# A change to a kernel

A Trainium2 kernel in Tile. Each change is traced through the code before it is run; then its result is given, and at the end why.

## The inputs

From the reference program:

~~~python
D_MODEL = 1024
BATCH = 1
SEQ = 1024
DEPTH = 1
DEC_BATCH = 8
DEC_SEQ = 4
PAST_LEN = 256
PAGE_SIZE = 128
HEAD_DIM = 64
H_A = 8
BRANCHES = ((128, 1), (512, 4), (2048, 16))
MAX_WINDOW = 2048
ATT_BLOCK = 128
H_B = 4
DK_B = 32
DV_B = 64
GATE_RANK = 16
GATE_TAU = 16.0
H_C = 4
DK_C = 32
DV_C = 64
LA_CHUNK = 16
W_A = H_A * HEAD_DIM
QK_B = H_B * DK_B
V_B = H_B * DV_B
QK_C = H_C * DK_C
V_C = H_C * DV_C
MIX_WIDTH = W_A + V_B + V_C
D_IN = 3 * W_A + 2 * QK_B + 2 * V_B + GATE_RANK + 2 * QK_C + 2 * V_C
N_KEYS = 128
N_EXPERTS = N_KEYS * N_KEYS
PEER_HEADS = 8
PEER_DKEY = 256
PEER_TOPK = 16
PEER_BLOCK = 128
NORM_EPS = 1e-6
kernel_name = "hymba_dilated_gla_retnet_peer_step"
_drawn_inputs = setup_inputs
def setup_inputs(seed: int = 0) -> dict:
    key = jax.random.key(seed)
    ks = jax.random.split(key, 18)
    f32 = jnp.float32
    w_buf = min(MAX_WINDOW, PAST_LEN)
    nrm = lambda k, shape, s: jax.random.normal(k, shape, f32) * s
    return {
        "x_prompt": nrm(ks[0], (BATCH, SEQ, D_MODEL), 1.0),
        "x_sample": nrm(ks[1], (DEC_BATCH, DEC_SEQ, D_MODEL), 1.0),
        "cache_kv_win": nrm(ks[2], (DEPTH, DEC_BATCH, w_buf, 2, H_A, HEAD_DIM), 1.0),
        "state_gla": nrm(ks[3], (DEPTH, DEC_BATCH, H_B, DK_B, DV_B), 1.0),
        "state_ret": nrm(ks[4], (DEPTH, DEC_BATCH, H_C, DK_C, DV_C), 1.0),
        "w_in": nrm(ks[5], (DEPTH, D_MODEL, D_IN), D_MODEL ** -0.5),
        "w_gate2": nrm(ks[6], (DEPTH, GATE_RANK, QK_B), GATE_RANK ** -0.5),
        "b_gate": nrm(ks[7], (DEPTH, QK_B), 0.1),
        "g_gla": 1.0 + nrm(ks[8], (DEPTH, DV_B), 0.01),
        "w_out": nrm(ks[9], (DEPTH, MIX_WIDTH, D_MODEL), MIX_WIDTH ** -0.5),
        "g_mix": 1.0 + nrm(ks[10], (DEPTH, D_MODEL), 0.01),
        "g_ffn": 1.0 + nrm(ks[11], (DEPTH, D_MODEL), 0.01),
        "w_pq": nrm(ks[12], (DEPTH, D_MODEL, PEER_HEADS * PEER_DKEY), D_MODEL ** -0.5),
        "sub_keys": nrm(ks[13], (DEPTH, 2, N_KEYS, PEER_DKEY // 2), (PEER_DKEY // 2) ** -0.5),
        "u_tab": nrm(ks[14], (DEPTH, N_EXPERTS, D_MODEL), D_MODEL ** -0.5),
        "v_tab": nrm(ks[15], (DEPTH, N_EXPERTS, D_MODEL), (PEER_HEADS * PEER_TOPK) ** -0.5),
        "g_final": 1.0 + nrm(ks[16], (D_MODEL,), 0.01),
    }
def setup_inputs(seed=0):
    import zlib
    import numpy as np
    out = dict(_drawn_inputs(seed))
    spreads = {}
    factors = {'g_gla': 143.758,
     'g_mix': 3.876,
     'g_ffn': 199.761,
     'g_final': 186.154,
     'cache_kv_win': 4.227}
    for name, (base, spread) in spreads.items():
        noise = np.random.default_rng([zlib.crc32(name.encode()), seed]).standard_normal(out[name].shape)
        drawn = base * np.exp(spread * noise) if base else spread * noise
        out[name] = __import__('jax').numpy.asarray(drawn.astype(out[name].dtype))
    for name, factor in factors.items():
        out[name] = (out[name] * factor).astype(out[name].dtype)
    return out
~~~

## The kernel

This version passes the check below. Parts that the changes do not touch are left out, as marked.

~~~python
import math
from contextlib import ExitStack
import numpy as np
import concourse.bass as bass
import concourse.tile as tile
from concourse import mybir
F32 = mybir.dt.float32
F32R = mybir.dt.float32r
BF = mybir.dt.bfloat16
I32 = mybir.dt.int32
U32 = mybir.dt.uint32
U16 = mybir.dt.uint16
U8 = mybir.dt.uint8
AF = mybir.ActivationFunctionType
OP = mybir.AluOpType
AX = mybir.AxisListType
PSUM = bass.MemoryType.PSUM
DRAM = bass.MemoryType.DRAM
D = 1024
NP = 1024
NS = 32
NT = NP + NS
EPS = 1e-6
NEG = -1e30
NCAND = 80
GROUPS = [[0], [1, 2], [3, 4], [5, 8], [6, 7]]
ORD = "nkgbq"
ORD0 = "gkqbvo"
ATT0 = 100
DENSE = [2, 3, 4, 5]
TD = sum(32 if t == 8 else 128 for t in DENSE)
TB = 8
EG = 4
EC = 8
PSG = (6, 7)
ATB = 4
NBB = 3
WB = 3
GB = 6
LOW = 10**6
LIN = 2
RB = 4
UB = 3
AB = 1
SCP = -200
O1B = 4
STB = 2
SCB = 1
DP = 3000
DLY = 1
ATTP = 1000
def shape_consts():
# ... lines 53 to 57 left out
    L = np.zeros((128, 9, 128), f)
    L[:, 0] = tp <= tt
    pm = np.zeros((128, 7, 64), np.int32)
    for s in range(7):
        H = 1 << s
# ... lines 63 to 74 left out
    same = a // 4 == b // 4
# ... lines 76 to 95 left out
    def bias(dist):
        cnt = ((dist <= 128).astype(int) + ((dist <= 512) & (dist % 4 == 0))
               + ((dist <= 2048) & (dist % 16 == 0)))
        cnt = np.where(dist >= 0, cnt, 0)
        lc = np.where(cnt > 0, np.log(np.maximum(cnt, 1)), NEG)
        return np.stack([np.where(cnt > 0, -s * dist + lc, NEG) for s in slopes])
# ... lines 102 to 104 left out
    row = np.arange(128)
# ... lines 106 to 109 left out
    for half in range(2):
# ... lines 111 to 117 left out
    for half in range(2):
# ... lines 119 to 124 left out
def build(tc, I, O):
    nc = tc.nc
    ctx = ExitStack()
    V, S, G, PE, SP = nc.vector, nc.scalar, nc.gpsimd, nc.tensor, nc.sync
    mctx = ExitStack()
    con = ctx.enter_context(tc.tile_pool(name="con", bufs=1))
    dr = ctx.enter_context(tc.tile_pool(name="dr", bufs=1, space=DRAM))
    gat = ctx.enter_context(tc.tile_pool(name="gat", bufs=1))
    t4p = {k: mctx.enter_context(tc.tile_pool(name="t_" + k, bufs=1)) for k in ("at", "kv", "nb")}
    big = mctx.enter_context(tc.tile_pool(name="big", bufs=1))
    wp = mctx.enter_context(tc.tile_pool(name="wp", bufs=1))
    t4p["na"] = mctx.enter_context(tc.tile_pool(name="t_na", bufs=1))
    mc = mctx.enter_context(tc.tile_pool(name="mc", bufs=1))
    t4p["st"] = mctx.enter_context(tc.tile_pool(name="t_st", bufs=1))
    sm = mctx.enter_context(tc.tile_pool(name="sm", bufs=1))
    t4p["tk"] = mctx.enter_context(tc.tile_pool(name="t_tk", bufs=1))
    ps = mctx.enter_context(tc.tile_pool(name="ps", bufs=1, space=PSUM))
    loads = []
    def cload(name, shape, src=None, pool=mc):
        x = pool.tile(shape, F32, name="c_" + name)
        loads.append(lambda: SP.dma_start(x, I[name] if src is None else src))
        return x
    def bcast(ap, n):
        return bass.AP(tensor=ap.tensor, offset=ap.offset, ap=[[0, 128], [1, n]])
    ident = cload("ident", [128, 128], pool=con)
    ggla = cload("g_gla", [128, 64], src=bcast(I["g_gla"], 64))
    lmat = cload("lmat", [128, 9 * 128])
    pmask = mc.tile([128, 7 * 64], U8, name="pmask")
    dmat = cload("dmat", [128, 512])
# ... lines 154 to 159 left out
    iota16 = con.tile([128, 256], BF, name="iota16")
    iota16v = iota16.rearrange("p (a k) -> p a k", k=16)
    mhalf = con.tile([128, 4], F32, name="mhalf")
    V.memset(mhalf, -0.5)
    x1d = dr.tile([NT, D], F32, name="x1d")
    h2d = dr.tile([NT, D], F32, name="h2d")
    h2Td = dr.tile([128, 8, TD], F32, name="h2Td")
    gsd = dr.tile([TD // TB, 128, 128 * TB], F32, name="gsd")
    gbT = mc.tile([17, 256], F32, name="gbT")
    G.memset(gbT, 1.0)
    sbd = {}
    for nm in ("gla", "ret"):
        sbd[nm] = mc.tile([128, 256], F32, name="sbd_" + nm)
        G.memset(sbd[nm], 0.0)
    def pj():
        return ps.tile([128, 512], F32, name="pj", bufs=2)
    def tq():
        return ps.tile([128, 512], F32, name="tq", bufs=2)
    def sp_():
        return ps.tile([128, 512], F32, name="s", bufs=2)
    def scr_():
        return ps.tile([128, 512], F32, name="scr", bufs=1) if SCB == 1 else pj()
    def sct_():
        return ps.tile([128, 512], F32, name="sct", bufs=SCB)
    def t4(n, tag, bufs):
        x = t4p[tag].tile([128, 1024], F32, name=tag, bufs=bufs)
        return x[:, :n]
    def na(n=1024):
        return t4(n, "na", 4)
    def nb(n=1024):
        return t4(n, "nb", NBB)
    def ta(n=1024):
        return t4(n, "at", ATB)
    def tkv(n=1024):
        return t4(n, "kv", 3)
    def tt(n=1024):
        return t4(n, "tk", 3)
    def consts():
        for f in loads:
            f()
        x0 = nb(256)
        SP.dma_start(x0, I["iota16"])
        V.tensor_copy(iota16, x0)
        x0 = nb(448).bitcast(I32)
        SP.dma_start(x0, I["pmask"])
        V.tensor_copy(pmask, x0)
    def small(shape, dt=F32, name="sm", bufs=4):
        return sm.tile(shape, dt, name=name, bufs=bufs)
    def rstd_of(ss, n, nm):
        r = con.tile([128, 1], F32, name="rs" + nm, bufs=4)
        V.tensor_scalar(ss[:n], ss[:n], EPS, None, op0=OP.add)
        G.tensor_tensor(r[:n], ss[:n], mhalf[:n, :1], op=OP.pow)
        return r
    def rms(x, n, nm, junk):
        ss = con.tile([128, 1], F32, name="ss" + nm, bufs=4)
        S.activation(junk[:n], x, AF.Square, scale=1.0 / 32.0, accum_out=ss[:n])
        return rstd_of(ss, n, nm)
    def rows(t):
        return (NP, NS) if t == 8 else (t * 128, 128)
    def transpose_to(dst, c0, src, n):
        for half in range(2):
            p = pj()
            for k in range(4):
                kt = half * 4 + k
                sx = src[half][:n, k * 128:(k + 1) * 128] if isinstance(src, tuple) else src[:n, kt * 128:(kt + 1) * 128]
                PE.transpose(p[:, k * 128:k * 128 + n], sx, ident[:n, :n])
            S.activation(dst[:, half * 4:half * 4 + 4, c0:c0 + n],
                         p.rearrange("p (k t) -> p k t", t=128)[:, :, :n], AF.Copy)
    peer_q = []
    def f(x):
        return x.bitcast(F32)
# ... lines 231 to 234 left out
    def wtile(src):
        w = wp.tile([128, 1024], F32, name="w", bufs=WB)
        SP.dma_start(w, src)
        return w.rearrange("p (k m) -> p k m", k=8)
    def wn(src):
        r = []
        for q in range(2):
            w = wp.tile([128, 1024], F32, name="w", bufs=WB)
            SP.dma_start(w, src[:, q * 1024:(q + 1) * 1024])
            w = w.rearrange("p (k m) -> p k m", k=4)
            r += [w[:, k] for k in range(4)]
        return r
    class Grp:
        def __init__(self, tiles):
            self.tiles = tiles
            self.T = sum(rows(t)[1] for t in tiles)
            self.off, c = {}, 0
            for t in tiles:
                self.off[t] = c
                c += rows(t)[1]
            self.has_s = tiles[-1] == 8
            self.pt = [t for t in tiles if t < 8]
    def inproj(g):
        tiles, T, off, has_s, pt = g.tiles, g.T, g.off, g.has_s, g.pt
        TP = 128 * len(pt)
        hT = wp.tile([128, 8, T], F32, name="hT", bufs=2)
        gmix = na()
        for t in tiles:
            r0, n = rows(t)
            x = na()
            SP.dma_start(x[:n], I["x"][r0:r0 + n])
            if t == tiles[0]:
                SP.dma_start(gmix, bcast(I["g_mix"], D))
            if t == 0:
                consts()
# ... lines 270 to 273 left out
        qT = big.tile([128, 4, T], F32, name="qT", bufs=2)
        qk = big.tile([128, 4, T], F32, name="qk", bufs=2)
        def proj(w, m, evac):
            p = pj()
            for kt in range(8):
                PE.matmul(p[:m, :T], w[:, kt, :m], hT[:, kt], start=kt == 0, stop=kt == 7)
            evac(p, 0, T)
        def ev_q(pr):
            def f(p, a, b):
                S.activation(qT[:, pr, a:b], p[:, :b - a], AF.Copy, scale=0.125)
            return f
        def ev_k(pr):
            def f(p, a, b):
                k = na(b - a)
                V.tensor_copy(k, p[:, :b - a])
                e = min(b, TP)
                c = pt[0] * 128 + a
                SP.dma_start(O["kT"][pr * 128:(pr + 1) * 128, c:c + e - a], k[:, :e - a])
                if b > TP:
                    SP.dma_start(O["kT"][pr * 128:(pr + 1) * 128, NP:], k[:, TP - a:])
            return f
        def ev_b(i):
            sc = 32 ** -0.5 if i % 2 == 0 else 1.0
            def f(p, a, b):
                S.activation(qk[:, i, a:b], p[:, :b - a], AF.Copy, scale=sc)
            return f
        def ev_g(p, a, b):
            V.tensor_copy(gbT[:16, a:b], p[:16, :b - a])
        nt = len(tiles)
        vv = big.tile([128, nt, 512], F32, name="vv", bufs=2)
        vb, vcc = vv[:, :, :256], vv[:, :, 256:]
        sil = big.tile([128, nt, 512], F32, name="sil", bufs=2)
        def nat(c):
            w = wn(I["w_nat"][c])
            for i, t in enumerate(tiles):
                n = rows(t)[1]
                p = pj()
                for kt in range(8):
                    PE.matmul(p[:n, :256], hT[:, kt, off[t]:off[t] + n], w[kt], start=kt == 0, stop=kt == 7)
                if c < 2:
                    vt = na(256)
                    S.activation(vt[:n], p[:n, :256], AF.Copy)
                    r0 = rows(t)[0]
                    SP.dma_start(O["v"][r0:r0 + n, c * 256:(c + 1) * 256], vt[:n])
                elif c in (2, 4):
                    S.activation((vb if c == 2 else vcc)[:n, i, :], p[:n, :256], AF.Copy)
                else:
                    th = na(256)
                    S.activation(th[:n], p[:n, :256], AF.Tanh, scale=0.5)
                    dst = sil[:n, i, (c // 2 - 1) * 256:(c // 2) * 256]
                    V.scalar_tensor_tensor(dst, th[:n], 1.0, p[:n, :256], op0=OP.add, op1=OP.mult)
        for x in (ORD0 if tiles[0] == 0 else ORD):
            if x in "nvo":
# ... lines 327 to 332 left out
            else:
                o, ev = {"k": (4, ev_k), "b": (8, ev_b), "q": (0, ev_q)}[x]
                for i in range(4):
                    proj(wtile(I["w_inT"][o + i]), 128, ev(i))
        g.__dict__.update(qT=qT, qk=qk, vb=vb, vcc=vcc, sil=sil, nt=nt)
        ls = g.ls = sm.tile([128, nt, 128], F32, name="ls", bufs=2)
        z = pj()
        for i, t in enumerate(tiles):
            n = rows(t)[1]
            PE.matmul(z[:n, i * 128:(i + 1) * 128], gbT[:, off[t]:off[t] + n], wg2b, start=True, stop=True)
        segs = ([(0, 128, 0, len(pt))] if pt else []) + ([(0, 32, nt - 1, nt)] if has_s else [])
        l1 = na(nt * 128).rearrange("p (k m) -> p k m", m=128)
        for a, n, i0, i1 in segs:
            zz = z.rearrange("p (k m) -> p k m", m=128)[:n, i0:i1]
            S.activation(l1[:n, i0:i1], zz, AF.Abs)
            S.activation(l1[:n, i0:i1], l1[:n, i0:i1], AF.Exp, scale=-1.0)
            S.activation(l1[:n, i0:i1], l1[:n, i0:i1], AF.Ln, bias=1.0)
            V.scalar_tensor_tensor(ls[:n, i0:i1], zz, 0.0, l1[:n, i0:i1], op0=OP.min, op1=OP.subtract)
    def attention(g):
        tiles, off, has_s, pt = g.tiles, g.off, g.has_s, g.pt
        qT, qk, vb, vcc, sil, nt, ls = g.qT, g.qk, g.vb, g.vcc, g.sil, g.nt, g.ls
        oa = g.oa = big.tile([128, nt, 512], F32, name="oa")
        def post(i, n, bps, cps, diag):
            pp = nb()
            ob, sq, oc = pp[:, :256], pp[:, 256:512], pp[:, 512:768]
            V.tensor_tensor(ob[:n].rearrange("p (h e) -> p h e", h=4),
                            vb[:n, i].rearrange("p (h e) -> p h e", h=4),
                            diag[:n, :, None].to_broadcast([n, 4, 64]), op=OP.mult)
            V.tensor_tensor(ob[:n], ob[:n], bps, op=OP.add)
            S.activation(sq[:n], ob[:n], AF.Square, scale=0.125)
            ms = small([128, 4], name="ms")
            V.tensor_reduce(ms[:n], sq[:n].rearrange("p (h e) -> p h e", h=4), axis=AX.X, op=OP.add)
            V.tensor_scalar(ms[:n], ms[:n], EPS, 4.0, op0=OP.add, op1=OP.mult)
            G.tensor_tensor(ms[:n], ms[:n], mhalf[:n], op=OP.pow)
            V.tensor_tensor(sil[:n, i, :256].rearrange("p (h e) -> p h e", h=4),
                            sil[:n, i, :256].rearrange("p (h e) -> p h e", h=4),
                            ggla[:n, None, :].to_broadcast([n, 4, 64]), op=OP.mult)
            V.tensor_tensor(ob[:n], ob[:n], sil[:n, i, :256], op=OP.mult)
            V.tensor_tensor(sil[:n, i, :256].rearrange("p (h e) -> p h e", h=4),
                            ob[:n].rearrange("p (h e) -> p h e", h=4),
                            ms[:n, :, None].to_broadcast([n, 4, 64]), op=OP.mult)
            mu = small([128, 4], name="mu")
            V.tensor_reduce(mu[:n], cps.rearrange("p (h e) -> p h e", h=4), axis=AX.X, op=OP.add)
            V.tensor_scalar(mu[:n], mu[:n], 1.0 / 64.0, None, op0=OP.mult)
            V.tensor_tensor(oc[:n].rearrange("p (h e) -> p h e", h=4), cps.rearrange("p (h e) -> p h e", h=4),
                            mu[:n, :, None].to_broadcast([n, 4, 64]), op=OP.subtract)
            S.activation(sq[:n], oc[:n], AF.Square, scale=0.125)
            mc = small([128, 4], name="mc")
            V.tensor_reduce(mc[:n], sq[:n].rearrange("p (h e) -> p h e", h=4), axis=AX.X, op=OP.add)
            V.tensor_scalar(mc[:n], mc[:n], EPS, 4.0, op0=OP.add, op1=OP.mult)
            G.tensor_tensor(mc[:n], mc[:n], mhalf[:n], op=OP.pow)
            V.tensor_tensor(oc[:n], oc[:n], sil[:n, i, 256:], op=OP.mult)
            V.tensor_tensor(sil[:n, i, 256:].rearrange("p (h e) -> p h e", h=4),
                            oc[:n].rearrange("p (h e) -> p h e", h=4),
                            mc[:n, :, None].to_broadcast([n, 4, 64]), op=OP.mult)
        def new_state(nm, kd, v, dec, tmp):
            p1 = tq()
            PE.transpose(p1[:, :128], kd, ident)
            kn = small([128, 128], name="kn", bufs=1)
            S.activation(kn, p1[:, :128], AF.Copy)
            p2 = tq()
            PE.matmul(p2[:, :256], kn, v, start=True, stop=True)
            V.tensor_tensor(tmp.rearrange("p (h e) -> p h e", h=4), p2[:, :256].rearrange("p (h e) -> p h e", h=4),
                            headsel[:, :, None].to_broadcast([128, 4, 64]), op=OP.mult)
            V.scalar_tensor_tensor(sbd[nm], sbd[nm], dec, tmp, op0=OP.mult, op1=OP.add)
        def linear(i, t):
            cs = slice(off[t], off[t] + 128)
            E = nb()
            for q in range(2):
                pe_ = sp_()
                PE.matmul(pe_, ls[:, i], lmat[:, q * 512:(q + 1) * 512], start=True, stop=True)
                S.activation(E[:, q * 512:(q + 1) * 512], pe_, AF.Exp)
            pe2 = sp_()
            PE.matmul(pe2[:, :128], ls[:, i], lmat[:, 1024:], start=True, stop=True)
            E3 = E.rearrange("p (l t) -> p l t", t=128)
            Xq, Xk = nb(), nb()
            S.activation(Xk[:, 896:], pe2[:, :128], AF.Exp)
            dec = small([128, 1], name="dec", bufs=1)
            V.tensor_copy(dec, E[:, 127:128])
            V.tensor_tensor(Xq.rearrange("p (l t) -> p l t", t=128), E3,
                            qk[:, 0, None, cs].to_broadcast([128, 8, 128]), op=OP.mult)
            V.tensor_tensor(Xk[:, :896].rearrange("p (l t) -> p l t", t=128), E3[:, 1:],
                            qk[:, 1, None, cs].to_broadcast([128, 7, 128]), op=OP.mult)
            V.tensor_tensor(Xk[:, 896:], Xk[:, 896:], qk[:, 1, cs], op=OP.mult)
            att = E[:, :512]
            G.memset(att, 0.0)
            yield
            for h in range(4):
                dst = sp_()
                hs = slice(32 * h, 32 * h + 32)
                for s in range(7):
                    Hh = 1 << s
                    rhs = Xq[hs, 128 * (1 + s):128 * (2 + s)].rearrange("p (n two h) -> p n two h", two=2, h=Hh)[:, :, 1]
                    PE.matmul(dst[:, s * 64:(s + 1) * 64].rearrange("p (n h) -> p n h", h=Hh),
                              Xk[hs, 128 * s:128 * (s + 1)], rhs, start=True, stop=True,
                              tile_position=(32 * h, 0))
                for s in range(7):
                    Hh = 1 << s
                    o = att[:, h * 128:(h + 1) * 128].rearrange("p (n two h) -> p n two h", two=2, h=Hh)[:, :, 1]
                    V.copy_predicated(o, pmask[:, s * 64:(s + 1) * 64].rearrange("p (n h) -> p n h", h=Hh),
                                      dst[:, s * 64:(s + 1) * 64].rearrange("p (n h) -> p n h", h=Hh))
            qkp = E[:, 768:896]
            V.tensor_tensor(qkp, qk[:, 0, cs], qk[:, 1, cs], op=OP.mult)
            yield
            dps = tq()
            PE.matmul(dps[:, :4], qkp, headsel, start=True, stop=True)
            diag = small([128, 4], name="diag", bufs=2)
            V.tensor_copy(diag, dps[:, :4])
            bo = tq()
            PE.matmul(bo[:, :256], Xq[:, :128], sbd["gla"], start=True, stop=False)
            for h in range(4):
                PE.matmul(bo[:, h * 64:(h + 1) * 64], att[:, h * 128:(h + 1) * 128], vb[:, i, h * 64:(h + 1) * 64],
                          start=False, stop=h == 3)
            new_state("gla", Xk[:, 7 * 128:], vb[:, i], dec, E[:, 512:768])
            ob1 = Xk[:, :256]
            S.activation(ob1, bo[:, :256], AF.Copy)
            yield
            rt = nb()
            attc, qd, kd = rt[:, :512], rt[:, 512:640], rt[:, 640:768]
            for h in range(4):
                dst = sp_()
                hs = slice(32 * h, 32 * h + 32)
                PE.matmul(dst[:, :128], qk[hs, 3, cs], qk[hs, 2, cs], start=True, stop=True, tile_position=(32 * h, 0))
                V.tensor_tensor(attc[:, h * 128:(h + 1) * 128], dst[:, :128], dmat[:, h * 128:(h + 1) * 128], op=OP.mult)
            V.tensor_tensor(qd, qk[:, 2, cs], gqk[:, :128], op=OP.mult)
            V.tensor_tensor(kd, qk[:, 3, cs], gqk[:, 128:256], op=OP.mult)
            yield
            co = tq()
            PE.matmul(co[:, :256], qd, sbd["ret"], start=True, stop=False)
            for h in range(4):
                PE.matmul(co[:, h * 64:(h + 1) * 64], attc[:, h * 128:(h + 1) * 128], vcc[:, i, h * 64:(h + 1) * 64],
                          start=False, stop=h == 3)
            new_state("ret", kd, vcc[:, i], gqk[:, 320:321], rt[:, 768:])
            post(i, 128, ob1, co[:, :256], diag)
            yield
        def softmax():
            for h in range(8):
                W = (pt[-1] + 1) * 128
                if h % 2 == 0:
                    kp, vp = tkv(W), tkv(W)
                    SP.dma_start(kp, O["kT"][h * 64:h * 64 + 128, :W])
                    vp = vp.rearrange("p (k c) -> p k c", c=128)
                    SP.dma_start(vp, O["v"][:W, h * 64:h * 64 + 128].rearrange("(k p) c -> p k c", p=128))
                bias = tkv()
                SP.dma_start(bias[:, 1024 - W:], I["bias_p"][h][:, 1024 - W:])
                hs = slice(64 * (h % 2), 64 * (h % 2) + 64)
                for i, t in enumerate(pt):
                    w = (t + 1) * 128
                    sb = ta(w)
                    nm = None
                    for a in range(0, w, 512):
                        b = min(a + 512, w)
                        sp = sp_()
                        PE.matmul(sp[:, :b - a], qT[hs, h // 2, off[t]:off[t] + 128], kp[hs, a:b], start=True, stop=True)
                        prev, nm = nm, small([128, 1], name="nm")
                        V.tensor_tensor_reduce(sb[:, a:b], sp[:, :b - a], bias[:, 1024 - w + a:1024 - w + b], -1.0,
                                               3e38 if prev is None else prev, OP.add, OP.min, nm)
                    den = small([128, 1], name="den")
                    S.activation(sb, sb, AF.Exp, scale=-1.0, bias=nm, accum_out=den)
                    pT = ta(w)
                    for a in range(0, t + 1, 4):
                        b = min(a + 4, t + 1)
                        p = tq()
                        for k in range(a, b):
                            PE.transpose(p[:, (k - a) * 128:(k - a + 1) * 128], sb[:, k * 128:(k + 1) * 128], ident)
                        S.activation(pT[:, a * 128:b * 128], p[:, :(b - a) * 128], AF.Copy)
                    o = tq()
                    for k in range(t + 1):
                        PE.matmul(o[:, :64], pT[:, k * 128:(k + 1) * 128], vp[:, k, 64 * (h % 2):64 * (h % 2) + 64],
                                  start=k == 0, stop=k == t)
                    V.reciprocal(den, den)
                    S.activation(oa[:, i, h * 64:(h + 1) * 64], o[:, :64], AF.Copy, scale=den)
                    yield
        def seq():
            for i, t in enumerate(pt):
                yield from linear(i, t)
        if pt:
# ... lines 510 to 520 left out
        if has_s:
            sample_linear(qk, off[8], ls[:32, nt - 1], vb[:32, nt - 1], vcc[:32, nt - 1],
                          lambda bps, cps, dg: post(nt - 1, 32, bps, cps, dg))
        if has_s:
            sample_attention(qT, off[8], oa[:32, nt - 1])
    def outproj(g):
        tiles, T, off, oa, sil, nt = g.tiles, g.T, g.off, g.oa, g.sil, g.nt
        oT = wp.tile([128, 8, T], F32, name="hT", bufs=2)
        for i, t in enumerate(tiles):
            transpose_to(oT, off[t], (oa[:, i], sil[:, i]), rows(t)[1])
        x1 = [na() for t in tiles]
        for i, t in enumerate(tiles):
            r0, n = rows(t)
            SP.dma_start(x1[i][:n], I["x"][r0:r0 + n])
        gffn = na()
        SP.dma_start(gffn, bcast(I["g_ffn"], D))
        for c in range(4):
            w = wn(I["w_outc"][c])
            for i, t in enumerate(tiles):
                n = rows(t)[1]
                p = pj()
                for kt in range(8):
                    PE.matmul(p[:n, :256], oT[:, kt, off[t]:off[t] + n], w[kt], start=kt == 0, stop=kt == 7)
                d = x1[i][:n, c * 256:(c + 1) * 256]
                V.tensor_tensor(d, d, p[:n, :256], op=OP.add)
        h2T = wp.tile([128, 8, T], F32, name="hT", bufs=2)
        for i, t in enumerate(tiles):
            r0, n = rows(t)
            SP.dma_start(x1d[r0:r0 + n], x1[i][:n])
            h2 = na()
            rs = rms(x1[i][:n], n, "b", h2)
            V.scalar_tensor_tensor(h2[:n], x1[i][:n], rs[:n], gffn[:n], op0=OP.mult, op1=OP.mult)
            if t not in DENSE:
                SP.dma_start(h2d[r0:r0 + n], h2[:n])
            transpose_to(h2T, off[t], h2, n)
            if t in DENSE:
                c = doff[t]
                SP.dma_start(h2Td[:, :, c:c + n], h2T[:, :, off[t]:off[t] + n])
        tk = {}
        for i, t in enumerate(tiles):
            tk[t] = (t4p["tk"].tile([128, 2, 8, 16], F32, name="tks", bufs=2), t4p["tk"].tile([128, 2, 8, 16], U16, name="tki", bufs=2))
        for m2 in range(8):
            qkT = wp.tile([128, 2, T], F32, name="qkT", bufs=2)
            for m in range(2):
# ... lines 565 to 568 left out
                S.activation(qkT[:, m], p[:, :T], AF.Copy)
            for i, t in enumerate(tiles):
                n = rows(t)[1]
                p = scr_()
                for m in range(2):
                    PE.matmul(p[:n, m * 128:(m + 1) * 128], qkT[:, m, off[t]:off[t] + n],
                              keysT[:, m * 128:(m + 1) * 128], start=True, stop=True)
                sc = small([128, 256], name="sc", bufs=2)
                S.activation(sc[:n], p[:n, :256], AF.Copy)
                ts, ti = tk[t]
                for m in range(2):
                    top16(sc[:n, m * 128:(m + 1) * 128], ts[:n, m, m2], ti[:n, m, m2], n, 128)
        for i, t in enumerate(tiles):
            eg = select(t, *tk[t])
            if t in DENSE:
                with tc.high_priority(-SCP):
                    scatter(t, *eg)
            else:
                peer_q.append((t,) + eg)
    def top16(src, vals, idx, n, w):
        tmp = small([128, 128], name="tmp16", bufs=1)
        V.max(vals[:, :8], src)
        V.match_replace(tmp[:n, :w], vals[:, :8], src, -3e38)
        V.max(vals[:, 8:], tmp[:n, :w])
        V.max_index(idx[:, :8], vals[:, :8], src)
        V.max_index(idx[:, 8:], vals[:, 8:], tmp[:n, :w])
    def select(t, ts, ti):
        n = rows(t)[1]
        cx = tt()
        cand = cx[:, :8 * NCAND].rearrange("p (h c) -> p h c", h=8)
        V.tensor_tensor(cand[:n, :, :16], ts[:n, 1], ts[:n, 0, :, 0:1].to_broadcast([n, 8, 16]), op=OP.add)
        V.tensor_tensor(cand[:n, :, 16:72].rearrange("p h (a b) -> p h a b", b=8),
                        ts[:n, 0, :, 1:8, None].to_broadcast([n, 8, 7, 8]),
                        ts[:n, 1, :, None, :8].to_broadcast([n, 8, 7, 8]), op=OP.add)
        V.tensor_tensor(cand[:n, :, 72:], ts[:n, 0, :, 8:], ts[:n, 1, :, 0:1].to_broadcast([n, 8, 8]), op=OP.add)
        top = cx[:, 640:768].rearrange("p (h k) -> p h k", k=16)
        scr = tt()
# ... lines 606 to 618 left out
        V.tensor_scalar(m1[:n, 1], pf[:n, 2], 72.0, 0.0, op0=OP.subtract, op1=OP.max)
        V.tensor_tensor(ab2[:n, 0], m1[:n, 0], m1[:n, 1], op=OP.add)
        V.tensor_scalar(m1[:n, 0], pf[:n, 0], 1.0, 8.0, op0=OP.is_equal, op1=OP.mult)
        V.tensor_tensor(m1[:n, 0], m1[:n, 0], pf[:n, 1], op=OP.add)
        V.scalar_tensor_tensor(ab2[:n, 1], pf[:n, 2], 72.0, m1[:n, 0], op0=OP.is_lt, op1=OP.mult)
        ij = cx[:, 768:].rearrange("p (c k) -> p c k", c=2)
        for c in range(2):
            oh = tt().bitcast(BF).rearrange("p (h a k) -> p h a k", h=8, a=16)
            rp = tt().bitcast(BF).rearrange("p (h a k) -> p h a k", h=8, a=16)
            S.activation(rp[:n], ti[:n, c, :, :, None].to_broadcast([n, 8, 16, 16]), AF.Copy)
            V.tensor_tensor(oh[:n], iota16v[:n, None].to_broadcast([n, 8, 16, 16]),
                            ab[:n, c, :, None, :].to_broadcast([n, 8, 16, 16]), op=OP.is_equal)
            V.tensor_tensor(oh[:n], oh[:n], rp[:n], op=OP.mult)
            for w in (8, 4, 2):
                V.tensor_tensor(oh[:n, :, :w], oh[:n, :, :w], oh[:n, :, w:2 * w], op=OP.add)
            V.tensor_tensor(ij[:n, c].rearrange("p (h k) -> p h k", k=16), oh[:n, :, 0], oh[:n, :, 1], op=OP.add)
        ex = scr[:, :128].rearrange("p (h k) -> p h k", k=16)
        V.tensor_tensor(ex[:n], top[:n], top[:n, :, 0:1].to_broadcast([n, 8, 16]), op=OP.subtract)
        gate = con.tile([128, 8, 16], F32, name="gate%d" % (t in DENSE), bufs=2 if t in DENSE else 3)
# ... lines 638 to 644 left out
        ei = con.tile([128, 128], I32, name="ei", bufs=3)
        V.scalar_tensor_tensor(ei[:n], ij[:n, 0], 128.0, ij[:n, 1], op0=OP.mult, op1=OP.add)
        return ei, gate
    def sample_linear(qk, c0, ls, vb, vcc, post):
        cs = slice(c0, c0 + 32)
# ... lines 650 to 656 left out
        E = es[:, :128]
        S.activation(E, pe_[:, :128], AF.Exp)
        E3 = E.rearrange("p (l t) -> p l t", t=32)
        Xq = es[:, 128:256].rearrange("p (l t) -> p l t", t=32)
        Xk = es[:, 256:384].rearrange("p (l t) -> p l t", t=32)
        V.tensor_tensor(Xq, E3, qk[:, 0, None, cs].to_broadcast([128, 4, 32]), op=OP.mult)
        V.tensor_tensor(Xk, E3, qk[:, 1, None, cs].to_broadcast([128, 4, 32]), op=OP.mult)
        att = ta(160)
        qkp, att = att[:, 128:], att[:32, :128]
# ... lines 666 to 680 left out
        dps = tq()
# ... lines 682 to 684 left out
        attc = es[:32, 384:]
# ... lines 686 to 695 left out
        for nm, qx, kx, v, at in (("gla", Xq[:, 0], Xk[:, 3], vb, att), ("ret", qd, kd, vcc, attc)):
# ... lines 697 to 741 left out
        post(outs[0], outs[1], diag)
    def sample_attention(qT, c0, dst):
        kvs = ta(640)
        ksT, vs = kvs[:, :128].rearrange("p (q t) -> p q t", q=4), kvs[:32, 128:]
# ... lines 746 to 760 left out
        for half in range(2):
# ... lines 762 to 775 left out
        for half in range(2):
# ... lines 777 to 788 left out
            S.activation(pT[:32, 256:], p[:32, 256:384], AF.Copy)
            pTs.append(pT)
            rd.append(den)
        for half in range(2):
            pT = pTs[half]
            o = tq()
            for b4 in range(4):
                b = half * 4 + b4
                vc = tkv().rearrange("p (k c) -> p k c", k=2)
                SP.dma_start(vc, I["vcache"][b].rearrange("(k p) c -> p k c", p=128))
                rs = slice(32 * b4, 32 * b4 + 32)
                for k in range(2):
                    PE.matmul(o[rs], pT[:, k * 128 + 32 * b4:k * 128 + 32 * b4 + 32], vc[:, k], start=k == 0, stop=False,
                              tile_position=(0, 32 * b4))
                PE.matmul(o[rs], pT[:32, 256 + 32 * b4:256 + 32 * b4 + 32], vs, start=False, stop=True,
                          tile_position=(0, 32 * b4))
            om = ta(512)
            V.scalar_tensor_tensor(om, o, rd[half], hmask, op0=OP.mult, op1=OP.mult)
            o2.append(om)
        f = tq()
        for half in range(2):
            PE.matmul(f[:32], sel[:, 32 * half:32 * half + 32], o2[half], start=half == 0, stop=half == 1)
        S.activation(dst, f[:32], AF.Copy)
    def final(acc, n, r0, gfin, q, junk=None, sq=None):
        if junk is None and sq is V:
            ss = con.tile([128, 1], F32, name="ssv", bufs=2)
            V.scalar_tensor_tensor(gfin[:n], acc, 1.0 / 1024.0, acc, op0=OP.mult, op1=OP.mult, accum_out=ss[:n])
            rs = rstd_of(ss, n, "v")
        else:
            rs = rms(acc, n, "f" if q is SP else "g", gfin if junk is None else junk)
        if junk is None:
            q.dma_start(gfin, bcast(I["g_final"], D))
        out = acc if junk is not None else gfin[:n]
        V.scalar_tensor_tensor(out, acc, rs[:n], gfin[:n], op0=OP.mult, op1=OP.mult)
        q.dma_start(O["y"][r0:r0 + n], out)
    def gather(t, ei, gate):
        r0, n = rows(t)
        inps = t in PSG
        R = 128 // n
        ncol, idx, gt = 128 // R, ei, gate.rearrange("p h k -> p (h k)")
        def gtile():
            return gat.tile([128, D], F32, name="g", bufs=GB)
        def wide():
            return gps[0].tile([128, D], F32, name="gacc", bufs=1) if inps else gat.tile([128, D], F32, name="gacc", bufs=1)
        if R > 1:
            idx = con.tile([128, ncol], I32, name="eip")
            gp = con.tile([128, ncol], F32, name="gatep")
# ... lines 836 to 841 left out
        for q in range(R):
            G.dma_start(x[q * n:(q + 1) * n], h2d[r0:r0 + n])
        if inps:
            S.activation(h2, x, AF.Copy)
        pre = gat.tile([128, 128], F32, name="pre", bufs=1)
        for e in range(ncol):
            g = gtile()
            G.indirect_dma_start(out=g, out_offset=None, in_=I["u_tab"],
                                 in_offset=bass.IndirectOffsetOnAxis(ap=idx[:, e:e + 1], axis=0))
            V.scalar_tensor_tensor(g, g, 1.0, h2, op0=OP.mult, op1=OP.mult, accum_out=pre[:, e:e + 1])
        act = pre
        S.activation(act[:, :ncol], pre[:, :ncol], AF.Gelu)
        V.tensor_tensor(act[:, :ncol], act[:, :ncol], gt, op=OP.mult)
        acc = wide()
        if R > 1:
            G.memset(acc, 0.0)
        x = gtile() if inps else acc
        G.dma_start(x[:n], x1d[r0:r0 + n])
        if inps:
            S.activation(acc, x, AF.Copy)
        for e in range(ncol):
            g = gtile()
            G.indirect_dma_start(out=g, out_offset=None, in_=I["v_tab"],
                                 in_offset=bass.IndirectOffsetOnAxis(ap=idx[:, e:e + 1], axis=0))
            V.scalar_tensor_tensor(acc, g, act[:, e:e + 1], acc, op0=OP.mult, op1=OP.add)
        for q in range(1, R):
            g = gtile()
            G.dma_start(g[:n], acc[q * n:(q + 1) * n])
            V.tensor_tensor(acc[:n], acc[:n], g[:n], op=OP.add)
        final(acc[:n], n, r0, gtile(), G, sq=None if inps else V)
    def scatter(t, gfl, gate):
        n = rows(t)[1]
        p = sct_()
        for q in range(2):
# ... lines 876 to 878 left out
        S.activation(tr[:, :3, :n], p[:, :384].rearrange("p (q t) -> p q t", t=128)[:, :, :n], AF.Copy)
        S.activation(tr[:, 3, :n], p[:, 256:256 + n], AF.Copy, scale=-1.0)
        for b in range(0, n, TB):
            st = t4p["st"].tile([128, 128, TB], F32, name="st", bufs=STB)
            for q in range(0, TB, 4):
                p = sct_()
                c = b + q
                for k in range(4):
                    if k % 2 == 0:
                        o2 = small([128, 2, 128], name="o2", bufs=2)
                        V.tensor_tensor(o2, iota128[:, None, :].to_broadcast([128, 2, 128]),
                                                     tr[:, 1, c + k:c + k + 2, None].to_broadcast([128, 2, 128]),
                                                     op=OP.is_equal)
                    i1, gt, ng = (tr[:, x, c + k:c + k + 1] for x in (0, 2, 3))
                    o1 = small([128, 128], name="o1", bufs=O1B)
                    S.activation(o1, iota128, AF.Abs, scale=-1.0, bias=i1)
                    S.activation(o1, o1, AF.Relu, scale=ng, bias=gt)
                    PE.matmul(p[:, k * 128:(k + 1) * 128], o2[:, k % 2], o1, start=True, stop=True)
                S.activation(st[:, :, q:q + 4], p.rearrange("p (k i) -> p i k", k=4), AF.Copy)
            SP.dma_start(gsd[(doff[t] + b) // TB], st.rearrange("p i t -> p (i t)"))
    gps = []
    def dense():
        dp, da, dv, dga, do, dgb = (ctx.enter_context(tc.tile_pool(name="d%d" % k, bufs=1, reuse_waits="tile"))
                                    for k in range(6))
        dps = ctx.enter_context(tc.tile_pool(name="dps", bufs=1, space=PSUM, reuse_waits="tile"))
        gps.append(dps)
        hl = dp.tile([128, 8, TD], F32R, name="hl")
        hh = dp.tile([128, 8, TD], F32R, name="hh")
        def raw():
            return dp.tile([128, D], F32, name="raw", bufs=RB)
        def split(x, hi, lo, eng):
            S.activation(hi, x, AF.Copy)
            eng.tensor_tensor(lo, x, f(hi), op=OP.subtract)
        for kt in range(8):
            x = raw()[:, :TD]
            SP.dma_start(x, h2Td[:, kt])
            split(x, hh[:, kt], hl[:, kt], V)
        oT = do.tile([128, 8, TD], F32, name="oT")
        gt = []
        def up(e):
            if e % EC == 0:
                x = (dga, dgb)[e // EC % 2].tile([128, TD // TB, EC * TB], F32, name="Gt")
                SP.dma_start(x, gsd[:, :, e * TB:(e + EC) * TB].rearrange("b p c -> p b c"))
                gt[:] = [x]
            u, v = raw(), raw()
            SP.dma_start(u, I["uT"][e])
            uh = dp.tile([128, 8, 128], F32R, name="uh", bufs=UB)
            ul = dp.tile([128, 8, 128], F32R, name="ul", bufs=UB)
            split(u.rearrange("p (k i) -> p k i", k=8), uh, ul, G)
            SP.dma_start(v, I["v_tab"][e * 128:(e + 1) * 128])
            vh = dv.tile([128, D], F32R, name="vh", bufs=EG)
            vl = dv.tile([128, D], F32R, name="vl", bufs=EG)
            split(v, vh, vl, G)
            p = dps.tile([128, TD], F32, name="pre", bufs=3)
            for n, (w, x) in enumerate(((uh, hh), (uh, hl), (ul, hh))):
                for kt in range(8):
                    PE.matmul(p, w[:, kt], x[:, kt], start=kt + n == 0, stop=kt == 7 and n == 2)
            S.activation(p, p, AF.Gelu)
            j = e % EC
            av = p.rearrange("p (b t) -> p b t", t=TB)
            V.tensor_tensor(av, av, gt[0][:, :, j * TB:(j + 1) * TB], op=OP.mult)
            ah = da.tile([128, TD], F32R, name="ah", bufs=EG + AB)
            al = da.tile([128, TD], F32R, name="al", bufs=EG + AB)
            split(p, ah, al, V)
            return vh, vl, ah, al
        def down(first, grp):
            for dt in range(8):
                p = dps.tile([128, TD], F32, name="out", bufs=3)
                ds = slice(dt * 128, (dt + 1) * 128)
                for j, (vh, vl, ah, al) in enumerate(grp):
                    for n, (w, x) in enumerate(((vh, ah), (vh, al), (vl, ah))):
                        PE.matmul(p, w[:, ds], x, start=j + n == 0, stop=j == EG - 1 and n == 2)
                if first:
                    V.tensor_copy(oT[:, dt], p)
                else:
                    V.tensor_tensor(oT[:, dt], oT[:, dt], p, op=OP.add)
        q = []
        for e in range(128):
            q.append(up(e))
            if len(q) == EG + DLY:
                down(e < EG + DLY, q[:EG])
                q = q[EG:]
        for k in range(0, len(q), EG):
            down(False, q[k:k + EG])
        for t in DENSE:
            r0, n = rows(t)
            x1 = raw()
            SP.dma_start(x1[:n], x1d[r0:r0 + n])
            ps = []
            for half in range(2):
                p = dps.tile([128, 512], F32, name="out", bufs=3)
                for k in range(4):
                    PE.transpose(p[:n, k * 128:(k + 1) * 128], oT[:, half * 4 + k, doff[t]:doff[t] + n], ident)
                ps.append(p)
            if t == DENSE[0]:
                gfin = raw()
                SP.dma_start(gfin, bcast(I["g_final"], D))
            for half in range(2):
                d = x1[:n, half * 512:(half + 1) * 512]
                V.tensor_tensor(d, d, ps[half][:n], op=OP.add)
            final(x1[:n], n, r0, gfin, SP, raw())
    gs = [Grp(t) for t in GROUPS]
    inproj(gs[0])
    with tc.high_priority(ATT0):
        attention(gs[0])
    outproj(gs[0])
    inproj(gs[1])
    for i in range(1, len(gs)):
        if i + 1 < len(gs):
            inproj(gs[i + 1])
        with tc.high_priority(ATTP):
            attention(gs[i])
        outproj(gs[i])
    mctx.close()
    with tc.high_priority(DP):
        dense()
    with tc.high_priority(-2 * LOW):
        for q in peer_q:
            gather(*q)
    ctx.close()
_OUTS = {"y": (NT, D), "kT": (512, NT), "v": (NT, 512), "st_gla": (128, 64), "st_ret": (128, 64),
         "sts_gla": (128, 8, 64), "sts_ret": (128, 8, 64)}
def _layout(i):
    c = np.ascontiguousarray
    def tiles_of(w, m):
        k, n = w.shape
        return c(w.reshape(8, 128, n // m, m).transpose(2, 1, 0, 3).reshape(n // m, 128, 8 * m))
    w = i["w_in"][0]
    o = np.cumsum([0, 512, 512, 512, 128, 128, 256, 256, 16, 128, 128, 256, 256])
    q = {k: w[:, o[j]:o[j + 1]] for j, k in enumerate("qa ka va qb kb vb rb gb qc kc vc gc".split())}
    a = {}
    a["x"] = c(np.concatenate([i["x_prompt"].reshape(NP, D), i["x_sample"].reshape(NS, D)]))
    a["w_inT"] = tiles_of(np.concatenate([q["qa"], q["ka"], q["qb"], q["kb"], q["qc"], q["kc"]], 1), 128)
    a["w_nat"] = tiles_of(np.concatenate([q["va"], q["vb"], q["rb"], q["vc"], q["gc"]], 1), 256)
    a["w_gb"] = tiles_of(q["gb"], 16)[0]
    a["w_outc"] = tiles_of(i["w_out"][0], 256)
    a["w_pqT"] = tiles_of(i["w_pq"][0], 128)
    a["keysT"] = c(i["sub_keys"][0].transpose(2, 0, 1).reshape(128, 256))
    a["wg2b"] = c(np.concatenate([i["w_gate2"][0], i["b_gate"]], 0))
    for k in ("g_mix", "g_ffn", "g_gla"):
        a[k] = c(i[k].reshape(-1))
    a["g_final"] = c(i["g_final"])
    a["u_tab"] = c(i["u_tab"][0])
    a["v_tab"] = c(i["v_tab"][0])
    a["uT"] = c(a["u_tab"].reshape(128, 128, 8, 128).transpose(0, 3, 2, 1)).reshape(128, 128, 1024)
    kv = i["cache_kv_win"][0]
# ... lines 1025 to 1030 left out
def kernel(**inputs):
    import concourse.bacc as bacc
    from concourse.bass_utils import run_bass_kernel_spmd
    arrays = _layout({k: np.asarray(v) for k, v in inputs.items()})
    nc = bacc.Bacc("TRN2", target_bir_lowering=False, num_devices=1)
    I = {k: nc.dram_tensor("in_" + k, v.shape, mybir.dt.from_np(v.dtype), kind="ExternalInput").ap()
         for k, v in arrays.items()}
    O = {k: nc.dram_tensor("out_" + k, s, F32, kind="ExternalOutput").ap() for k, s in _OUTS.items()}
    with tile.TileContext(nc, schedule_with_timeline_sim=True) as tc:
        build(tc, I, O)
    r = run_bass_kernel_spmd(nc, [{"in_" + k: v for k, v in arrays.items()}], core_ids=[0]).results[0]
    return _results(r)
def _results(r):
    g = {k: r["out_" + k] for k in _OUTS}
    k_all = g["kT"].T.reshape(NT, 8, 64)
    v_all = g["v"].reshape(NT, 8, 64)
    kv = np.stack([k_all, v_all], 1)
    st = lambda s: s.reshape(1, 1, 4, 32, 64)
    sts = lambda s: s.reshape(4, 32, 8, 64).transpose(2, 0, 1, 3)[None]
    return (g["y"][:NP].reshape(1, NP, D), g["y"][NP:].reshape(8, 4, D),
            kv[:NP].reshape(1, 1, NP, 2, 8, 64), kv[NP:].reshape(1, 8, 4, 2, 8, 64),
            st(g["st_gla"]), sts(g["sts_gla"]), st(g["st_ret"]), sts(g["sts_ret"]))
~~~

## The check

Each version is built for the chip and then run in the instruction-level simulator with its race detector on. The run must end, and the outputs must be finite and agree with the reference within bounds. A version can fail by a data race, a semaphore race, a deadlock, NaN or inf, wrong values, a read of memory that it has not written, or a refusal by the build. The simulator fills memory that was never written with NaN and refuses most reads of bytes that still belong to an earlier tile. Tile gives a tile its slot at its first write; tiles of one tag take their slots in the order in which the code first writes them, while other ready work may be reordered; a deadlock over slots is found when the kernel is built.

## Change 1, to the kernel above

~~~diff
--- before.py
+++ after.py
@@ -417,20 +417,25 @@
             att = E[:, :512]
             G.memset(att, 0.0)
             yield
-            for h in range(4):
+            att4 = att.rearrange("p (h t) -> p h t", h=4)
+            for s0 in range(0, 7, 2):
                 dst = sp_()
-                hs = slice(32 * h, 32 * h + 32)
-                for s in range(7):
+                ss = range(s0, min(s0 + 2, 7))
+                for s in ss:
                     Hh = 1 << s
-                    rhs = Xq[hs, 128 * (1 + s):128 * (2 + s)].rearrange("p (n two h) -> p n two h", two=2, h=Hh)[:, :, 1]
-                    PE.matmul(dst[:, s * 64:(s + 1) * 64].rearrange("p (n h) -> p n h", h=Hh),
-                              Xk[hs, 128 * s:128 * (s + 1)], rhs, start=True, stop=True,
-                              tile_position=(32 * h, 0))
-                for s in range(7):
+                    for h in range(4):
+                        hs = slice(32 * h, 32 * h + 32)
+                        c = (s - s0) * 256 + h * 64
+                        rhs = Xq[hs, 128 * (1 + s):128 * (2 + s)].rearrange("p (n two h) -> p n two h", two=2, h=Hh)[:, :, 1]
+                        PE.matmul(dst[:, c:c + 64].rearrange("p (n h) -> p n h", h=Hh),
+                                  Xk[hs, 128 * s:128 * (s + 1)], rhs, start=True, stop=True,
+                                  tile_position=(32 * h, 0))
+                for s in ss:
                     Hh = 1 << s
-                    o = att[:, h * 128:(h + 1) * 128].rearrange("p (n two h) -> p n two h", two=2, h=Hh)[:, :, 1]
-                    V.copy_predicated(o, pmask[:, s * 64:(s + 1) * 64].rearrange("p (n h) -> p n h", h=Hh),
-                                      dst[:, s * 64:(s + 1) * 64].rearrange("p (n h) -> p n h", h=Hh))
+                    o = att4.rearrange("p k (n two h) -> p k n two h", two=2, h=Hh)[:, :, :, 1]
+                    m = pmask[:, s * 64:(s + 1) * 64].rearrange("p (n h) -> p n h", h=Hh)
+                    d = dst[:, (s - s0) * 256:(s - s0) * 256 + 256].rearrange("p (k n h) -> p k n h", k=4, h=Hh)
+                    V.copy_predicated(o, m[:, None].to_broadcast([128, 4, 64 // Hh, Hh]), d)
             qkp = E[:, 768:896]
             V.tensor_tensor(qkp, qk[:, 0, cs], qk[:, 1, cs], op=OP.mult)
             yield
@@ -449,11 +454,12 @@
             yield
             rt = nb()
             attc, qd, kd = rt[:, :512], rt[:, 512:640], rt[:, 640:768]
+            dst = sp_()
             for h in range(4):
-                dst = sp_()
                 hs = slice(32 * h, 32 * h + 32)
-                PE.matmul(dst[:, :128], qk[hs, 3, cs], qk[hs, 2, cs], start=True, stop=True, tile_position=(32 * h, 0))
-                V.tensor_tensor(attc[:, h * 128:(h + 1) * 128], dst[:, :128], dmat[:, h * 128:(h + 1) * 128], op=OP.mult)
+                PE.matmul(dst[:, h * 128:(h + 1) * 128], qk[hs, 3, cs], qk[hs, 2, cs], start=True, stop=True,
+                          tile_position=(32 * h, 0))
+            V.tensor_tensor(attc, dst, dmat, op=OP.mult)
             V.tensor_tensor(qd, qk[:, 2, cs], gqk[:, :128], op=OP.mult)
             V.tensor_tensor(kd, qk[:, 3, cs], gqk[:, 128:256], op=OP.mult)
             yield
~~~

### Trace

**Step 1. What each hunk alters.**
- Hunk 1, the gated branch of `linear`. The outer loop over heads `h` becomes a loop over pairs of levels, `for s0 in range(0, 7, 2)`. Each `dst = sp_()` (tag "s", bufs=2, `[128, 512]` F32) now holds two levels by four heads at `c = (s - s0) * 256 + h * 64`. The copy under the mask covers all four heads at once through `att4`, a broadcast `m` and a four-dim `d`. Touched: `att` (in `E`), `Xq`, `Xk`, `pmask`, and the PSUM slots of tag "s".
- Hunk 2, the retention branch of `linear`. One `dst = sp_()` replaces four, and head `h` writes `dst[:, h * 128:(h + 1) * 128]`. One `tensor_tensor` over 512 columns replaces four over 128. Touched: `attc`, `dmat`, one slot of tag "s".
- No pool, tag, bufs count or semaphore is declared anew.

**Step 2. Columns of `dst` in hunk 1, by hand.**
For s0=0, `ss` is 0, 1. Level 0 takes c = 0, 64, 128, 192 and level 1 takes c = 256, 320, 384, 448, so the last column written is 511. For s0=2 and s0=4 the layout is the same. For s0=6, `min(s0 + 2, 7)` gives 7, so `ss` is only 6 and columns 0 to 255 are written. The reader takes `(s - s0) * 256` to `+256`, that is 0:256 for s=6. Does it read columns 256:512 of the last tile? No; only s=6 is in `ss`, so nothing unwritten is read.

**Step 3. The views and the shapes.**
`att4` is p, 4, 128. For s=0, Hh=1, `o` is `[128, 4, 64, 1]`; for s=3, Hh=8, it is `[128, 4, 8, 8]`; for s=6, Hh=64, it is `[128, 4, 1, 64]`. `m[:, None].to_broadcast([128, 4, 64 // Hh, Hh])` has the same shape, and `d` with k=4 and h=Hh gives 256/4/Hh = 64, 8, 1 for n. All three agree. Element (k, n, h) of `d` is column k*64 + n*Hh + h, which is where head k's matmul with the output split `(n h)` put it. The old destination was `att[:, h*128...]`, and `att4[:, k]` is the same 128 columns. Values match the old arrangement.

**Step 4. Legality of the masked copy.**
Does an extra free dim exceed an operand? Each operand has the partition plus three free dims. `select` already builds operands of this kind, such as `[n, 8, 16, 16]` with step-0 broadcasts, for `tensor_tensor`, and the 4-D operand layout leaves room for three. Only `d` is in PSUM; `m` (U8) and `o` are in SBUF, so the limit of one PSUM tensor input holds. Nothing shown refuses it.

**Step 5. Who writes the sources.**
`Xq[hs, 128*(1+s):...]` goes up to column 1024 at s=6, and `Xk[hs, 128*s:...]` up to 896. Both are written by the `tensor_tensor` calls above the first `yield`. `att` is zeroed by `G.memset(att, 0.0)`, and Tile orders the copies behind it. `dmat` is `cload("dmat", [128, 512])`, loaded by `consts()`. These reads have writers.

**Step 6. Accumulation bits.**
Every matmul in both hunks is `start=True, stop=True`, alone on its columns. A later `start` in the bank clears bits, but not data, and no matmul with `start=False` follows in that tile. No sum is lost through this.

**Step 7. Which part of the array writes which bank.**
Each matmul has K=32 rows from `hs = slice(32 * h, 32 * h + 32)` and `tile_position=(32 * h, 0)`, with an output on 128 partitions. Before the change, one `dst` belonged to one `h`, so all seven matmuls into a bank came from one row tile. The next `h` got the other of two slots, and the third had to wait for the first slot's masked copies to end.

After the change, first trip, s0=0, s=0, all into one 2 KiB tile, hence one bank:
- h=0: rows 0–31, position (0, 0), columns 0–63, partitions 0–127.
- h=1: rows 32–63, position (32, 0), columns 64–127, partitions 0–127.
- h=2: rows 64–95, columns 128–191.
- h=3: rows 96–127, columns 192–255.

Then s=1 repeats the four row tiles at columns 256 to 511.

Does anything keep h=0 and h=1 apart? Both are on TensorE, between them no other engine's instruction stands, and their columns are disjoint. Tile puts only queue order between two TensorE instructions on one bank, and names row tiles as the exception where that is not enough. The Trainium skill's page "TensorE: Matmul & The Clock Gate" states that matmuls in distinct row groups run concurrently, with starts about 4 ns apart. In-order completion does not help: 64 columns take far longer than 4 ns to stream, so the writes overlap in time.

The Trainium skill's page "PSUM — Partial Sum Buffer" says that different row tiles may not access the same bank at the same time, that software must synchronise them, and that two such writes of one tiling mode into one bank and quadrant raise `PSUM_COLLISION` from 4 fp32 columns per matmul. Here each writes 64 columns into all four quadrants of one bank. Disjoint columns do not excuse it, because the unit is bank by quadrant. The suspicion leads to a fault.

**Step 8. A middle and the last trip.**
At s0=4, s=4 and s=5 repeat the sequence 0, 32, 64, 96, 0, 32, 64, 96 into one bank. At s0=6 the sequence runs once. Every neighbouring pair in the stream is on different row tiles of the same bank, so the fault does not depend on a schedule that reorders other work.

**Step 9. Hunk 2 by the same measure.**
`dst[:, h * 128:(h + 1) * 128]` with `tile_position=(32 * h, 0)` for h=0..3 is again four row tiles in one bank, now 128 columns each. Before, each had its own `sp_()`. The `V.tensor_tensor` that used to follow each matmul and free its slot is gone from between them. The same fault occurs a second time. The shapes `attc`, `dst`, `dmat` are all `[128, 512]` and agree.

**Step 10. Slots and deadlock.**
`linear` still writes four `dst` tiles in hunk 1 and now one in hunk 2, with two slots of tag "s". Each is consumed by VectorE straight after its matmuls, before the next tile is needed, so no slot is held across a later request. No cycle arises.

**Step 11. Comparison with a nearby use.**
`sample_attention` writes `o[rs]` with `tile_position=(0, 32 * b4)`: column tiles on disjoint quadrants of one bank, which the PSUM rules allow. It lends no support to the row tiles here. `sample_linear` is partly left out and decides nothing.

**Step 12. Weighing.**
Indices, shapes, masks and slots close. The one fault is the unordered writes of row tiles h=0 and h=1 into one PSUM bank, met first in `linear` for tile 0 at s0=0, and again in the retention branch. In the arithmetic alone the values would be right, so the forecast is that the race detector stops the run on a PSUM bank conflict between two TensorE writes. What remains open is only whether the simulator treats TensorE's program order as enough.

Verdict before the run: it fails with a data race (chance of passing: 8 in 100).

### Result

The version failed with a data race.

~~~text
PsumBankConflict: PSUM bank conflict (core 0): PE WRITE(s_523) and the earlier PE WRITE(s_523) both use PSUM bank 3, partitions 0-31, and nothing orders them: the earlier instruction is PE instruction #174 and engine PE is only synchronized with PE instructions through #172. PSUM collision: two Tensor Engine matmuls from different row tiles (stationary operands at SBUF partitions 0 and 32, tiling mode 32x128) write the same PSUM bank quadrant (partitions 0-127 and 0-127) without ordering. The PE array runs different row tiles of one tiling mode concurrently; on trn2 this is NRT error 1004 (PSUM_COLLISION) at 4 or more fp32 columns per matmul and silently wrong sums at 1-2 columns.
Prior Instruction I-524 :  PE Matmult wait:S[DVE_49]>=23 out=[dt.float32@s_523_set:[[512, 128], [1, 64]]] in=[dt.float32@nb_476_set+129:[[1024, 32], [2, 64]], dt.float32@nb_477_set:[[1024, 32], [1, 128]]] start_tensor_calc=True stop_tensor_calc=True tile_size=(32, 128) tile_position=(0, 0) 
Current Instruction I-525 :  PE Matmult out=[dt.float32@s_523_set+64:[[512, 128], [1, 64]]] in=[dt.float32@nb_476_set+32897:[[1024, 32], [2, 64]], dt.float32@nb_477_set+32768:[[1024, 32], [1, 128]]] start_tensor_calc=True stop_tensor_calc=True tile_size=(32, 128) tile_position=(32, 0) 
~~~

## Trying a fix

Step 7 found this fault: I-524 and I-525 are the s=0 matmuls of h=0 and h=1, at tile positions (0, 0) and (32, 0), writing s_523 at offsets 0 and 64 in bank 3. Step 9's retention branch needs the same cure: no row tiles sharing a bank.

~~~diff
--- before.py
+++ after.py
@@ -424,11 +424,11 @@
                 for s in ss:
                     Hh = 1 << s
-                    for h in range(4):
-                        hs = slice(32 * h, 32 * h + 32)
-                        c = (s - s0) * 256 + h * 64
-                        rhs = Xq[hs, 128 * (1 + s):128 * (2 + s)].rearrange("p (n two h) -> p n two h", two=2, h=Hh)[:, :, 1]
-                        PE.matmul(dst[:, c:c + 64].rearrange("p (n h) -> p n h", h=Hh),
-                                  Xk[hs, 128 * s:128 * (s + 1)], rhs, start=True, stop=True,
-                                  tile_position=(32 * h, 0))
+                    c = (s - s0) * 256
+                    xm = E[:, 512 + c:768 + c]
+                    xq = Xq[:, 128 * (1 + s):128 * (2 + s)].rearrange("p (n two h) -> p n two h", two=2, h=Hh)[:, :, 1]
+                    V.tensor_tensor(xm.rearrange("p (k n h) -> p k n h", k=4, h=Hh),
+                                    xq[:, None].to_broadcast([128, 4, 64 // Hh, Hh]),
+                                    headsel[:, :, None, None].to_broadcast([128, 4, 64 // Hh, Hh]), op=OP.mult)
+                    PE.matmul(dst[:, c:c + 256], Xk[:, 128 * s:128 * (s + 1)], xm, start=True, stop=True)
                 for s in ss:
                     Hh = 1 << s
@@ -456,8 +456,8 @@
             attc, qd, kd = rt[:, :512], rt[:, 512:640], rt[:, 640:768]
             dst = sp_()
-            for h in range(4):
-                hs = slice(32 * h, 32 * h + 32)
-                PE.matmul(dst[:, h * 128:(h + 1) * 128], qk[hs, 3, cs], qk[hs, 2, cs], start=True, stop=True,
-                          tile_position=(32 * h, 0))
+            V.tensor_tensor(attc.rearrange("p (h t) -> p h t", h=4),
+                            qk[:, 2, None, cs].to_broadcast([128, 4, 128]),
+                            headsel[:, :, None].to_broadcast([128, 4, 128]), op=OP.mult)
+            PE.matmul(dst, qk[:, 3, cs], attc, start=True, stop=True)
             V.tensor_tensor(attc, dst, dmat, op=OP.mult)
             V.tensor_tensor(qd, qk[:, 2, cs], gqk[:, :128], op=OP.mult)
~~~

Each former group of four row tiles becomes one matmul over 128 rows, with other heads' query rows zeroed, so no two row tiles share a bank. Columns stay the same, and the masked queries use idle parts of E and rt without new space. The batched reads remain. The risks are that headsel, defined in left-out lines, is likely but not visibly exact 0 or 1, and that its four-dim broadcast may be refused. Chance of passing: 87 in 100.

The patched version passed the check.

The run confirms that the conflict is gone and that the masked layout gives values within bounds; no chip ran it. The patch cures the fault: one 128-row matmul per level, and one for retention. It gives up the heads' concurrent row tiles and adds eight VectorE multiplications, yet keeps the seven batched masked copies. That `headsel` holds 0 or 1 was guessed, since the lines that define it are left out. Retention was not tested alone.

## Why change 1 failed

The rule is that of the PSUM page, repeated by the message: different row tiles of one tiling mode run concurrently and may not write one bank and quadrant unordered, disjoint columns or not. In the passing kernel each head had its own `dst = sp_()`, and a slot came back only after the VectorE reads that wait for its matmuls. A chip would be harmed: at 64 columns, above the limit of 4, the page and the message give error 1004.

The trace in hindsight. The forecast was right, and by the true cause; step 7 decided it.

Step 8 is false where it says "Every neighbouring pair in the stream is on different row tiles of the same bank". The 28 matmuls form 27 neighbouring pairs, of which 24 share a bank; the 3 pairs across a change of `dst` do not. The finding stands. The columns, shapes and slot counts of steps 2, 3, 5 and 10 recount correctly.

The result settles step 12's doubt whether TensorE's program order is enough, and the build accepted the four-dim masked copy and found no deadlock. The failing run did not reach step 3's values. The patched version keeps that column layout and the masked copy, and its outputs agreed with the reference.

To carry over. When a change packs several small-K matmuls into one PSUM tile, check whether their stationary operands start at different partitions (row tiles): two such writes of one tiling mode into one bank and quadrant need a wait or an explicit drain between them or separate banks, even when their columns are disjoint. Where neither fits, one full-K matmul with the other heads' rows zeroed needs no row tiles.
